# A change to a kernel

A Trainium2 kernel in Tile. Each change is traced through the code before it is run; then its result is given, and at the end why.

## The inputs

From the reference program:

~~~python
D_MODEL = 2048
BATCH = 1
SEQ = 512
DEPTH = 1
DEC_BATCH = 8
DEC_SEQ = 8
PAST_LEN = 512
PAGE_SIZE = 128
RET_HEADS = 4
RET_DK = 256
RET_DV = 256
RET_WIDTH = RET_HEADS * RET_DV
RET_CHUNK = 128
NSA_HEADS = 16
NSA_KV = 4
NSA_REP = NSA_HEADS // NSA_KV
HEAD_DIM = 64
NSA_WIDTH = NSA_HEADS * HEAD_DIM
CMP_LEN = 32
CMP_STRIDE = 16
CMP_HIDDEN = 256
SEL_BLK = 64
SEL_TOPK = 16
WINDOW = 512
WIN_QBLK = 128
SEL_QBLK = 32
SCALE = HEAD_DIM ** -0.5
D_MIX = RET_WIDTH + NSA_WIDTH
SPLITS = (RET_HEADS * RET_DK, RET_HEADS * RET_DK, RET_WIDTH, RET_WIDTH, NSA_WIDTH, 6 * NSA_KV * HEAD_DIM, 3 * NSA_HEADS)
D_IN = sum(SPLITS)
D_FF = 5632
CONV_W = 3
EPS = 1e-6
kernel_name = 'retnet_nsa_hymba_convffn_step'
_drawn_inputs = setup_inputs
def setup_inputs(seed: int = 0) -> dict:
    key = jax.random.key(seed)
    ks = iter(jax.random.split(key, 32))
    def nrm(shape, scale):
        return jax.random.normal(next(ks), shape, jnp.float32) * scale
    n_pages = PAST_LEN // PAGE_SIZE
    n_used = DEC_BATCH * n_pages
    n_pool = n_used + max(1, n_used // 4)
    win_buf = min(WINDOW, PAST_LEN)
    L = DEPTH
    return {
        'x_prompt': nrm((BATCH, SEQ, D_MODEL), 1.0),
        'x_sample': nrm((DEC_BATCH, DEC_SEQ, D_MODEL), 1.0),
        'cache_kv': nrm((L, n_pool, PAGE_SIZE, 4, NSA_KV, HEAD_DIM), 1.0),
        'cache_win': nrm((L, DEC_BATCH, win_buf, 2, NSA_KV, HEAD_DIM), 1.0),
        'state_ret': nrm((L, DEC_BATCH, RET_HEADS, RET_DK, RET_DV), 0.5),
        'state_conv': nrm((L, DEC_BATCH, CONV_W - 1, 2 * D_FF), 1.0),
        'page_table': jax.random.permutation(next(ks), n_pool)[:n_used].reshape(DEC_BATCH, n_pages).astype(jnp.int32),
        'g_attn': 1.0 + nrm((L, D_MODEL), 0.1),
        'w_in': nrm((L, D_MODEL, D_IN), D_MODEL ** -0.5),
        'q_norm': 1.0 + nrm((L, HEAD_DIM), 0.1),
        'k_norm_cmp': 1.0 + nrm((L, HEAD_DIM), 0.1),
        'k_norm_slc': 1.0 + nrm((L, HEAD_DIM), 0.1),
        'k_norm_win': 1.0 + nrm((L, HEAD_DIM), 0.1),
        'cmp_pe': nrm((L, 2, CMP_LEN, HEAD_DIM), 0.5),
        'cmp_w1': nrm((L, 2, CMP_LEN, HEAD_DIM, CMP_HIDDEN), (CMP_LEN * HEAD_DIM) ** -0.5),
        'cmp_b1': nrm((L, 2, CMP_HIDDEN), 0.01),
        'cmp_w2': nrm((L, 2, CMP_HIDDEN, HEAD_DIM), CMP_HIDDEN ** -0.5),
        'cmp_b2': nrm((L, 2, HEAD_DIM), 0.01),
        'ret_gn': 1.0 + nrm((L, RET_HEADS, RET_DV), 0.1),
        'w_out': nrm((L, D_MIX, D_MODEL), D_MIX ** -0.5),
        'g_ffn': 1.0 + nrm((L, D_MODEL), 0.1),
        'w_up': nrm((L, D_MODEL, 2 * D_FF), D_MODEL ** -0.5),
        'conv_w': nrm((L, CONV_W, 2 * D_FF), CONV_W ** -0.5),
        'conv_b': nrm((L, 2 * D_FF), 0.01),
        'w_down': nrm((L, D_FF, D_MODEL), D_FF ** -0.5),
    }
def setup_inputs(seed=0):
    import zlib
    import numpy as np
    out = dict(_drawn_inputs(seed))
    spreads = {}
    factors = {'q_norm': 3.494, 'k_norm_cmp': 8.0, 'cmp_b1': 8.0, 'cmp_b2': 8.0, 'conv_b': 8.0}
    for name, (base, spread) in spreads.items():
        noise = np.random.default_rng([zlib.crc32(name.encode()), seed]).standard_normal(out[name].shape)
        drawn = base * np.exp(spread * noise) if base else spread * noise
        out[name] = __import__('jax').numpy.asarray(drawn.astype(out[name].dtype))
    for name, factor in factors.items():
        out[name] = (out[name] * factor).astype(out[name].dtype)
    return out
~~~

## The kernel

This version passes the check below. Parts that the changes do not touch are left out, as marked.

~~~python
from collections import deque
from contextlib import ExitStack
import numpy as np
import concourse.bass as bass
from concourse import mybir
from concourse.bass import ds
F32 = mybir.dt.float32
F32R = mybir.dt.float32r
I32 = mybir.dt.int32
AF = mybir.ActivationFunctionType
ALU = mybir.AluOpType
AX = mybir.AxisListType
PSUM = bass.MemoryType.PSUM
DRAM = bass.MemoryType.DRAM
NT = 576
NP = 512
HB = 288
# ... lines 18 to 22 left out
PSB = {"fa": 4, "zp": 2}
# ... lines 24 to 26 left out
class Stream:
# ... lines 28 to 41 left out
    def add(self, key, ap, shape, sub):
        if key not in self.raws:
            self.raws[key] = (ap, shape)
            self.raw_order.append(key)
        self.chunks.append((key, sub))
        self.last_use[key] = len(self.chunks) - 1
        return len(self.chunks) - 1
# ... lines 49 to 51 left out
        t = self.k.wpool.tile([128] + list(shape), F32, name="raw", tag="raw", bufs=self.raw_bufs)
# ... lines 53 to 67 left out
        src = sub(self.raw_tiles[key])
# ... lines 69 to 90 left out
    def get(self, j):
        if j >= self.prepped:
            self.prep_to(j + 1)
        if j >= self.split:
            self._lo()
        return self.parts.pop(j)
# ... lines 97 to 101 left out
class Clock:
    def __init__(self):
        self.at = {"pe": 0.0, "dve": 0.0, "act": 0.0, "pool": 0.0, "sync": 0.0}
# ... lines 105 to 107 left out
    def issue(self, eng, outs, ins, cost, dma=0.0):
# ... lines 109 to 111 left out
        for x in ins:
            t = max(t, self.written.get(x, -1e9) + 180)
        for x in outs:
            t = max(t, self.read.get(x, -1e9) + 180)
        self.at[eng] = t + cost
# ... lines 117 to 119 left out
        for x in ins:
            self.read[x] = max(self.read.get(x, 0.0), end)
# ... lines 122 to 136 left out
    def ready(self, *tiles):
        return max([self.written.get(t.tensor.name, 0.0) for t in tiles], default=0.0)
# ... lines 139 to 186 left out
class ActCost:
    def __init__(self):
        self.table = None
    def __call__(self, f, a, kw):
        fn = a[2] if len(a) > 2 else kw.get("func")
        c = 1.0 * _n(a[0]) + (110 if kw.get("accum_out") is not None else 10)
# ... lines 193 to 205 left out
class Pool:
    def __init__(self, pool, clock, bufs):
        self.pool, self.clock, self.bufs, self.rings = pool, clock, bufs, {}
    def tile(self, shape, dtype, name, tag=None, bufs=None):
        kw = {} if bufs is None else {"bufs": bufs}
        t = self.pool.tile(shape, dtype, name=name, **({} if tag is None else {"tag": tag}), **kw)
        ring = self.rings.setdefault(tag or name, deque())
        ring.append(t.tensor.name)
        if len(ring) > (bufs or self.bufs):
            old, c = ring.popleft(), self.clock
            c.read[t.tensor.name] = max(c.read.get(old, 0.0), c.written.get(old, 0.0))
        return t
class Thread:
    def __init__(self, gen, time, last):
        self.gen, self.time, self.last, self.eng, self.done = gen, time, last, "pe", False
class Kern:
    def __init__(self, tc, a):
# ... lines 223 to 227 left out
        self.slots = {}
        self.held = set()
    def pool(self, es, name, bufs=1, **kw):
# ... lines 231 to 239 left out
        while not all(t.done for t in ths):
            yield WAIT
    def step(self, th):
        k = self.clock
        while True:
# ... lines 245 to 269 left out
            elif isinstance(d, tuple):
# ... lines 271 to 315 left out
    def split_ps(self, hi, lo, src, p):
        self.held.add(p.tensor.name)
        return self.spawn(self._split(hi, lo, src, p), first=True)
    def split_sb(self, hi, lo, src):
        return self.spawn(self._split(hi, lo, src), first=True)
    def _split(self, hi, lo, src, p=None):
# ... lines 322 to 338 left out
    def ps(self, tag):
        if tag == "zp":
            t = self.psum.tile([128, 1024], F32, name=tag, tag=tag, bufs=PSB[tag])
            self.slots.setdefault(tag, deque(maxlen=PSB[tag])).append(t.tensor.name)
            return t
        i = min(range(PSB[tag]), key=lambda i: self.bank_free(tag, i))
        t = self.psum.tile([128, 512], F32, name=tag, tag=f"{tag}{i}", bufs=1)
        self.slots[tag, i] = t.tensor.name
        return t
    def bank_free(self, tag, i):
        s = self.slots.get((tag, i))
        if s is None:
            return i - 10.0
        if s in self.held:
            return 1e18
        return max(self.clock.read.get(s, 0.0), self.clock.written.get(s, 0.0))
    def slot_free(self, tag):
        if tag == "fa":
            return min(self.bank_free(tag, i) for i in range(PSB[tag]))
        s = self.slots.get(tag, ())
        if len(s) < PSB[tag]:
            return 0.0
        return max(self.clock.read.get(s[0], 0.0), self.clock.written.get(s[0], 0.0))
    def want(self, tag, hold=False):
# ... lines 363 to 366 left out
        if hold:
            self.held.add(t.tensor.name)
        return t
    def done(self, t):
        self.held.discard(t.tensor.name)
    def zp(self):
        free = self.slot_free("zp")
        t = self.ps("zp")
        self.clock.read[t.tensor.name] = free
        return t
    @staticmethod
    def halves(ps):
        return ps.rearrange("p (a b) -> p a b", a=2)[:, :, :HB]
# ... lines 380 to 384 left out
    def gemm(self, tiles, on_kt=None, before=None, ahead=None):
        outs = [self.zp() for _ in tiles]
        nq = len(tiles[0][0])
        for q in range(nq):
            parts = [self.st.get(t[0][q]) for t in tiles]
            for i in range(4):
                if before:
                    before(tiles[0][2][4 * q + i])
                for t, o, (hi, lo) in zip(tiles, outs, parts):
# ... lines 394 to 402 left out
                    for n, (w, x, m) in enumerate(passes):
                        for h in range(2):
                            self.mm(o[:m, 512 * h:512 * h + HB], w[:, i, :m], x[:, HB * h:HB * h + HB],
# ... lines 406 to 460 left out
        p = self.ps("fa")
# ... lines 462 to 464 left out
        p = self.ps("fa")
# ... lines 466 to 492 left out
    def x_tile(self, kt):
# ... lines 494 to 496 left out
        p = self.ps("fa")
        for t in range(4):
            self.tr(p[:, 128 * t:128 * t + 128], x[:, t, 128 * i:128 * i + 128])
        if i == 0:
            if self.px:
                self.done(self.px)
            self.px = self.ps("fa")
            self.held.add(self.px.tensor.name)
# ... lines 505 to 522 left out
        src, o = (x[:, t], self.ss[:, t, b:b + 1]) if t < 4 else (d, self.ssd[:, b:b + 1])
# ... lines 524 to 536 left out
    def x_rstd(self, r):
        p = self.ps("fa")
        for t in range(4):
            self.tr(p[:, 128 * t:128 * t + 128], r[:, t:t + 1].to_broadcast([128, 128]))
        self.act(self.rstd[:, :NP], p)
        pd = self.ps("fa")
        self.tr(pd[:, :64], r[:64, 4:5].to_broadcast([64, 128]))
        self.act(self.rstd[:, NP:], pd[:, :64])
# ... lines 545 to 549 left out
    def ev(self, ps, M=128, scale=None):
        z = self.z()
        r = self.h2(self.rstd[:M])
# ... lines 553 to 558 left out
    def gates_done(self, ps):
# ... lines 560 to 564 left out
        tt(z[:48], z[:48], self.rstd[:48], ALU.mult)
# ... lines 566 to 633 left out
    def kv_done(self, kind, gp, ps):
# ... lines 635 to 643 left out
        elif kind in ("k_cmp", "v_cmp"):
# ... lines 645 to 892 left out
    def att_group(self, pool, st, g, dc, blk):
# ... lines 894 to 896 left out
        def load(kind, n):
# ... lines 898 to 901 left out
            elif kind == "q":
# ... lines 903 to 914 left out
        for i, (kind, n) in enumerate(items):
# ... lines 916 to 926 left out
            elif kind == "q":
# ... lines 928 to 1053 left out
    def att_values(self, pool, st, g, r, half, spans, P, m, ths):
# ... lines 1055 to 1118 left out
        if all(st.get((("mix", g, i), "n")) == 4 for i in range(2)):
# ... lines 1120 to 1232 left out
        add = lambda c0, c1, col: self.nc.vector.tensor_tensor_reduce(
            out=P[:, pc + c0:pc + c1], in0=p[:, c0:c1], in1=bias[:, pc + c0:pc + c1], scale=1.0,
            scalar=-3e38, op0=ALU.add, op1=ALU.max, accum_out=m[:, col:col + 1])
# ... lines 1236 to 1442 left out
        of = pool.tile([128, 2, NP], F32, name="of", tag="of")
# ... lines 1444 to 1621 left out
    def xload(self, ot, pool, tags):
        if ot < 16:
            x = pool.tile([128, NT], F32, name="xr", tag=tags[ot % 2])
            self.nc.sync.dma_start(out=x, in_=self.xT[ot])
            return x
    def part_done(self, ot, ps, x):
        h = self.z("hx")
        self.nc.vector.tensor_tensor(self.h2(h), self.halves(ps), self.h2(x), ALU.add)
        self.nc.gpsimd.dma_start(out=self.xT[ot], in_=h)
    def out_done(self, ot, ps, x):
        nc = self.nc
        i = ot % 8
        h = x
        nc.vector.tensor_tensor(self.h2(h), self.halves(ps), self.h2(x), ALU.add)
        nc.gpsimd.dma_start(out=self.xT[ot], in_=h)
        X = self.z("X")
        nc.vector.scalar_tensor_tensor(X, h, self.vec[:, 16 + ot:17 + ot], self.rstd, op0=ALU.mult, op1=ALU.mult)
# ... lines 1639 to 1644 left out
        first, second = X[:, :HB], X[:, HB:]
        parts = {}
        if ot < 8:
            t = self.z("T12")
            self.sub(t[:, :HB], second, first)
            parts = {"B11": first, "T1": t[:, :HB]}
            self.halfway = X, t
        else:
            X0, t = self.halfway
            u = self.z("T34")
            self.sub(t[:, HB:], second, t[:, :HB])
            self.sub(u[:, HB:], first, t[:, HB:])
            self.sub(u[:, :HB], second, X0[:, HB:])
            parts = {"B21": first, "T4": u[:, HB:], "T2": t[:, HB:], "B22": second, "T3": u[:, :HB]}
            if ot == 15:
                parts = {n: parts[n] for n in ("T4", "B21", "T2", "T3", "B22")}
                square()
        for n, src in parts.items():
            self.act(self.B[n][0][i // 4][:, i % 4], src)
        def rest():
# ... lines 1665 to 1667 left out
            if ot < 15:
                square()
        self.rest = rest
    def second_norm(self):
        def use(i, r):
            c, r = (slice(NP, NT), r[:, 64:128]) if i else (slice(0, NP), r)
            self.nc.vector.tensor_copy(self.rstd[:, c], r)
        yield from self.norms([self.ssq], NT, self.ones, 2048, use, self.xroot)
    def ffn_consts(self):
        nc, a = self.nc, self.a
        pool = self.fpool
        self.cw = pool.tile([128, 4, 88], F32, name="cw", tag="cw")
        for j in range(4):
# ... lines 1681 to 1686 left out
            nc.vector.tensor_copy(self.cw[:, j], p[:, :88])
            yield 0
        self.prev = pool.tile([128, 88, 16], F32, name="prev", tag="prev")
        src = self.rows_by_tile.rearrange("f r p -> (f r) p")
        for i in range(11):
# ... lines 1692 to 1696 left out
            nc.vector.tensor_copy(self.prev[:, 8 * i:8 * i + 8].rearrange("p a b -> p (a b)"), p[:, :128])
            yield 0
    PRODUCTS = {"P1": ("A11", "B11", 0), "P6": ("S2", "T2", 1), "P5": ("S1", "T1", 2), "P7": ("S3", "T3", 1),
                "P2": ("A12", "B21", 0), "P3": ("S4", "B22", 2), "P4": ("A22", "T4", 1)}
    ORDER = ("P1", "P6", "P5", "P7", "P2", "P3", "P4")
    ORDER0 = ("P1", "P4", "P2", "P5", "P6", "P3", "P7")
    PLACES = {"A22": (0, 8), "A12": (2,), "A21": (4, 10), "S2": (6,)}
# ... lines 1704 to 1706 left out
        src = self.w_up[1024 * k:1024 * k + 1024, c:c + 128].rearrange("(k p) c -> p k c", p=128)
        if name == "A11":
            t = self.wpool.tile([128, 8, 128], F32, name="raw", tag="raw", bufs=2)
# ... lines 1710 to 1718 left out
    def wsum(self, f, name):
        w = self.W
        out, x, y, op = {"S1": ("A21", "A21", "A22", ALU.add), "S2": (None, "S1", "A11", ALU.subtract),
                         "S3": ("A11", "A22", "S2", ALU.subtract), "S4": ("S2", "A12", "S2", ALU.subtract)}[name]
# ... lines 1723 to 1729 left out
        for src in self.W[f, self.PRODUCTS[self.sequence(f)[i]][0]]:
# ... lines 1731 to 1734 left out
        for n, (hi, src) in enumerate(self.parts):
# ... lines 1736 to 1749 left out
    def bank(self, b):
        return self.Z[b][:, :HB]
    def u_part(self, s, half, src):
        tt = self.nc.vector.tensor_tensor
        U, r = self.U[s], self.rstd
        if half == 0:
            tt(U[:, 2:2 + HB], src, r[:, :HB], ALU.mult)
        else:
            n = NP - HB
            tt(U[:, 2 + HB:2 + NP], src[:, :n], r[:, HB:NP], ALU.mult)
# ... lines 1760 to 1762 left out
    def u_prev(self, f, s):
        d = self.U[s][:, NP + 2:FW].rearrange("p (b i) -> p b i", i=10)
        self.nc.gpsimd.tensor_copy(d[:, :, 0:2], self.prev[:, 44 * s + f].rearrange("p (b r) -> p b r", b=8))
    def copies(self, f, i):
        p = self.sequence(f)[i]
        if p == "P1":
            z = self.z("su")
            self.s1, self.u2 = z[:, :HB], z[:, HB:]
            self.s = self.s1
            self.act(self.s1, self.bank(0))
        elif p == "P4" and f == 0:
            z = self.z("s4")
            self.s, self.p4 = z[:, :HB], z[:, HB:]
            self.act(self.p4, self.bank(1))
        elif p == "P5" and f == 0:
            self.c5 = self.z("c5")[:, :HB]
            self.act(self.c5, self.bank(2))
    def evict(self, f, i):
# ... lines 1781 to 1784 left out
        elif p == "P6":
            tt(self.u2, self.bank(1), self.s, ALU.add)
        elif p == "P7":
            u3 = self.z("u3")[:, :HB]
# ... lines 1789 to 1796 left out
        elif p == "P2":
            self.u_part(0, 0, self.bank(0))
            self.u_prev(f, 0)
        elif p == "P3":
            tt(self.u2, self.bank(2), self.u2, ALU.add)
            self.u_part(0, 1, self.u2)
        elif p == "P4":
            tt(self.s1, self.bank(1), self.s1, ALU.add)
            self.u_part(1, 0, self.s1)
    def tap(self, f, s):
        U, c, w = self.U[s], 44 * s + f, self.cw
        self.act(self.C[s], U[:, 2:FW], AF.Identity, scale=w[:, 2, c:c + 1], bias=w[:, 3, c:c + 1])
    def taps(self, f, s):
        t, U, c, w = self.C[s], self.U[s], 44 * s + f, self.cw
        for j in range(2):
            self.nc.vector.scalar_tensor_tensor(t, U[:, j:j + FW - 2], w[:, j, c:c + 1], t, op0=ALU.mult, op1=ALU.add)
    def gate(self, f):
        nc = self.nc
        A, B = self.C
        g = self.z("g")
        nc.vector.tensor_tensor(g[:, :NP], A[:, :NP], B[:, :NP], ALU.mult)
        d = lambda t: bass.AP(tensor=t.tensor, offset=t[:, NP + 2:NP + 3].offset, ap=[t.ap[0], [10, 8], [1, 8]])
        nc.vector.tensor_tensor(g[:, NP:NT].rearrange("p (b t) -> p b t", b=8), d(A), d(B), ALU.mult)
        nc.gpsimd.dma_start(out=self.gd[:, f], in_=g)
    def keep_tail(self, f, s):
        U = self.U[s]
        if f % 7 == 0:
            self.cst[s] = self.fpool.tile([128, 18, 7], F32, name="cst", tag=f"cst{s}", bufs=1)
        tail = bass.AP(tensor=U.tensor, offset=U[:, NP:NP + 1].offset, ap=[U.ap[0], [10, 9], [1, 2]])
        self.nc.gpsimd.tensor_copy(self.cst[s][:, :, f % 7].rearrange("p (k r) -> p k r", r=2), tail)
    def convolve(self, f, i):
        if f < 0:
            return
        if i == 0:
            self.tap(f, 0)
        elif i == 1:
            self.tap(f, 1)
            self.taps(f, 0)
            for s in range(2):
                self.keep_tail(f, s)
            if f % 7 == 6 or f == 43:
                for s in range(2):
                    self.spawn(self.tails(f, s))
        elif i == 2:
            self.act(self.C[0], self.C[0], AF.Silu)
        elif i == 3:
            self.taps(f, 1)
        elif i == 4:
            self.gate(f)
    LATE = {0: ((0, "S1"),), 1: ((0, "S2"),), 2: ((0, "S3"),), 3: ((0, "S4"),), 5: ((1, "S1"),), 6: ((1, "S2"),)}
    SUMS = {0: ((0, "S3"),), 2: ((0, "S4"),), 5: ((1, "S1"),), 6: ((1, "S2"),)}
    LOADS = {1: ("A11",), 2: ("A21", "A22"), 4: ("A12",)}
    def before_slot(self, f, i):
        parts = self.parts
        after = (f, i - 1) if i else (f - 1, 6)
# ... lines 1852 to 1854 left out
        elif i == 6:
            self.st.prep_to(2)
        if after[0] >= 0:
            self.copies(*after)
            if i == 4 or i == 0:
                self.evict(*after)
        if n[0] < 44:
            self.second_parts()
        if after[0] >= 0 and i not in (0, 4):
            self.evict(*after)
        self.convolve(f - 1, i)
        for df, name in (self.SUMS if f else self.LATE).get(i, ()):
            if f + df < 44:
                self.wsum(f + df, name)
        if f < 43:
            for name in self.LOADS.get(i, ()):
                self.weights(f + 1, name)
        elif i in (1, 4):
            self.st.load()
        return parts
    def tails(self, f, s):
        nc, a = self.nc, self.a
        n = f % 7 + 1
        yield self.cst[s]
        p = yield from self.want("fa", hold=True)
        self.tr(p[:126, :128], self.cst[s].rearrange("p k j -> p (k j)"))
        t = self.z("ct")[:126, :128]
        yield "act", p
        self.act(t, p[:126, :128])
        self.done(p)
        d = self.dram(f"ct{f}{s}", (126, 128))
        nc.gpsimd.dma_start(out=d, in_=t)
        cols = slice((44 * s + f - n + 1) * 128, (44 * s + f + 1) * 128)
        d = d.rearrange("(k j) p -> k j p", j=7)[:, :n]
        for rows, dst in ((slice(0, 2), a["conv_prompt"][0, 0]),
                          (slice(2, 18), a["conv_sample"][0].rearrange("b r c -> (b r) c"))):
            nc.gpsimd.dma_start(out=dst[:, cols].rearrange("k (j p) -> k j p", p=128), in_=d[rows])
    def operand(self, name, n, half):
        return self.bpool.tile([128, 4, HB], F32R, name=name + n, tag=f"{name}{n}{half}")
    def load_first(self, h):
        hi, lo = [self.operand(("B11", "T2")[h], n, 0) for n in "hl"]
        x = lo.bitcast(F32)
        self.nc.sync.dma_start(out=x, in_=self.gd[:, 0:4, HB * h:HB * h + HB])
        self.gs.append((hi, lo))
        return [lambda: self.split(hi, lo, x)]
    def build(self, c):
        names = [name for _, name, _ in (self.PRODUCTS[p] for p in self.ORDER)]
        B = self.B = {name: [self.operand(name, n, c % 2) for n in "hl"] for name in names}
        x = {name: B[name][1].bitcast(F32) for name in names}
        k = 8 * c - 4
        for name, kt, h in (("B11", k, 0), ("T1", k, 1), ("B22", k + 4, 1), ("B21", k + 4, 0)):
            self.nc.sync.dma_start(out=x[name], in_=self.gd[:, kt:kt + 4, HB * h:HB * h + HB])
        first = lambda n, c, src: self.act(B[n][0][:, c], src)
        second = lambda n, c, src: self.sub(B[n][1][:, c], src, B[n][0].bitcast(F32)[:, c])
        todo, t = [], {}
        def temp(n, c, p, q):
            t[n] = self.z("t")[:, :2 * HB].rearrange("p (k c) -> p k c", k=2)
            self.sub(t[n], p, q)
            first(n, c, t[n])
        def steps(c):
            b11, b12, b21, b22 = [x[n][:, c] for n in ("B11", "T1", "B21", "B22")]
            yield lambda: temp("T3", c, b22, b12)
            yield lambda: (temp("T1", c, b12, b11), second("T3", c, t["T3"]))
            yield lambda: (temp("T2", c, b22, t["T1"]), second("T1", c, t["T1"]))
            yield lambda: (second("T2", c, t["T2"]), self.sub(t["T2"], b21, t["T2"]), first("T4", c, t["T2"]))
            yield lambda: second("T4", c, t["T2"])
        for c in (slice(0, 2), slice(2, 4)):
            todo += steps(c)
        al = slice(0, 4)
        todo[8:8] = [lambda: (first("B11", al, x["B11"]), first("B21", al, x["B21"]))]
        todo += [lambda: (second("B11", al, x["B11"]), first("B22", al, x["B22"])),
                 lambda: second("B21", al, x["B21"]), lambda: second("B22", al, x["B22"])]
        return todo, B
    def down_weights(self, n, part):
        if n >= 40:
            return
        r, c = 512 + 1024 * (n // 8), 256 * (n % 8) + 128 * part
        src = self.w_down[r:r + 1024, c:c + 128].rearrange("(k p) c -> p k c", p=128)
        if part == 0:
            t = self.wpool.tile([128, 8, 128], F32, name="raw", tag="raw", bufs=2)
            self.nc.sync.dma_start(out=t, in_=src)
            self.V[n, "A11"], self.V[n, "A12"] = t[:, :4], t[:, 4:]
        else:
# ... lines 1938 to 1943 stand in the diff
        if n >= 40:
            return
        v = self.V
        out, x, y, op = {"S1": ("A21", "A21", "A22", ALU.add), "S2": (None, "S1", "A11", ALU.subtract),
                         "S3": ("A11", "A22", "S2", ALU.subtract), "S4": ("S2", "A12", "S2", ALU.subtract)}[name]
        v[n, name] = v[n, out] if out else self.vblock(name.lower())
        self.nc.vector.tensor_tensor(v[n, name], v[n, x], v[n, y], op)
    def down_first(self, t):
        if t < 280:
            src = self.V[t // 7, self.PRODUCTS[self.ORDER[t % 7]][0]]
            hi = self.wpool.tile([128, 4, 128], F32R, name="whi", tag="whi", bufs=4)
            self.act(hi, src)
            self.vs[t] = hi, src
    def down_second(self, t):
        if t < 280:
            hi, src = self.vs[t]
            lo = self.wpool.tile([128, 4, 128], F32R, name="wlo", tag="wlo", bufs=4)
            self.sub(lo, src, hi.bitcast(F32))
            self.vs[t] = hi, lo
    def down_product(self, t, B):
        _, name, bank = self.PRODUCTS[self.ORDER[t % 7]]
        first = t % 7 < 3
        o = self.bank(bank)
        hi, lo = self.vs.pop(t)
        bhi, blo = B[name]
        for n, (w, x) in enumerate(((hi, bhi), (hi, blo), (lo, bhi))):
            for kt in range(4):
                self.mm(o, w[:, kt], x[:, kt], first and n == 0 and kt == 0, n == 2 and kt == 3, skip_group_check=True)
                if kt % 2:
                    self.pump()
    def down_evict(self, t):
        n, p = t // 7, self.ORDER[t % 7]
        c, j = n // 8, n % 8
        add = lambda out, x: self.nc.vector.tensor_tensor(out, x, out, ALU.add)
        Y = self.Y[j] if j < 7 else None
        bank = self.bank(self.PRODUCTS[p][2])
        a, b = [[self.hT[2 * j + m][:, HB * h:HB * h + HB] for h in range(2)] for m in range(2)]
        if p == "P1":
            if Y is None:
                for x in (a[1], b[1], b[0]):
                    add(x, bank)
            elif c == 0:
                self.act(Y, bank)
            else:
                add(Y, bank)
            return
        add({"P6": a[1], "P3": a[1], "P5": b[1], "P7": b[1], "P2": a[0], "P4": b[0]}[p], bank)
        if c == 4:
            if p in ("P6", "P5", "P2") and j < 7:
                add({"P6": a[1], "P5": b[1], "P2": b[0]}[p], Y)
            elif p in ("P3", "P4"):
                self.spawn(self.store_y(2 * j + (p == "P4")))
    def load_h(self, ot):
        t = self.hT[ot] = self.place(ot, name="hT")
        self.nc.sync.dma_start(out=t, in_=self.xT[ot])
    def store_y(self, ot):
        nc, a = self.nc, self.a
        h = self.hT[ot]
        p = yield from self.want("fa")
        for t in range(4):
            self.tr(p[:, 128 * t:128 * t + 128], h[:, 128 * t:128 * t + 128])
        yt = self.z("yt")[:, :512].rearrange("p (a b) -> p a b", a=4)
        self.act(yt, p.rearrange("p (a b) -> p a b", a=4))
        yield 0
        p = yield from self.want("fa")
        self.tr(p[:64, :128], h[:, NP:NT])
        yd = self.z("yd")[:64, :128]
        nc.vector.tensor_copy(yd, p[:64, :128])
        c = slice(128 * ot, 128 * ot + 128)
        nc.sync.dma_start(out=a["y_prompt"][0, :, c].rearrange("(t p) c -> p t c", p=128), in_=yt)
        nc.sync.dma_start(out=a["y_sample"].rearrange("b t d -> (b t) d")[:, c], in_=yd)
        yield 0
    def run(self):
        tc, nc, a = self.tc, self.nc, self.a
        with ExitStack() as es:
            pool = lambda n: self.pool(es, n)
            self.dpool = es.enter_context(tc.tile_pool(name="scr", bufs=1, space=DRAM))
            self.psum = es.enter_context(tc.tile_pool(name="ps", bufs=1, space=PSUM))
            self.cpool = pool("consts")
            self.wpool = pool("w")
# ... lines 2024 to 2056 left out
            self.rstd = self.cpool.tile([128, NT], F32, name="rstd")
            with ExitStack() as xs:
# ... lines 2059 to 2067 left out
                def before(kt):
# ... lines 2069 to 2076 left out
                    elif kt % 4 == 2:
# ... lines 2078 to 2105 left out
            for n, (p, ids) in enumerate(jobs):
# ... lines 2107 to 2114 left out
                elif p[0] == "gates":
                    self.add_post(self.gates_done(ps))
                elif p[0] == "q":
                    self.add_post(self.q_done(p[1], ps))
                else:
                    self.add_post(self.ret_done(p[1], *p[2], ps))
            x = [self.xload(ot, pp, ("cos", "sin")) for ot in range(2)]
            for ot in range(16):
                ps, = self.gemm([(outs[0][ot], 128, list(range(8, 16)), self.mixs)], before=self.mixed)
                self.part_done(ot, ps, x.pop(0))
                x.append(self.xload(ot + 2, pp, ("cos", "sin")))
            self.drain()
            mid.close()
            lower.close()
            self.finish(es, late, w_down)
    def background(self):
        yield from self.compress()
        yield from self.attend()
        yield from self.decode()
        yield from self.retention()
    def finish(self, es, outs, w_down):
        nc, a = self.nc, self.a
        self.fpool = self.pool(es, "ffn", side="right")
        self.bpool = self.pool(es, "big", side="right")
        self.spawn(self.ffn_consts())
        self.cst, self.ssq, self.W = [None, None], None, {}
        self.B = {name: [[self.operand(name, n, half) for half in range(2)] for n in "hl"]
                  for _, name, _ in self.PRODUCTS.values()}
        order = [o for i in range(8) for o in (i, i + 8)]
        def xload(n):
            if n < 16:
                x = self.z("xr")
                nc.sync.dma_start(out=x, in_=self.xT[order[n]])
                return x
        def free(kt):
            if kt == 0:
                self.weights(0, "A11")
                self.weights(0, "A22")
            elif kt in (1, 2):
                self.weights(0, ("A12", "A21")[kt - 1])
            elif kt == 6:
                self.U = [self.place(12 + s, (128, FW), "u") for s in range(2)]
                for U in self.U:
                    nc.gpsimd.memset(U[:, 0:2], 0.0)
            elif kt == 7:
                self.C = [self.place(14 + s, (128, FW - 2), "C") for s in range(2)]
                self.first_parts(0, 0)
                self.second_parts()
        def later(kt):
            if kt == 4 and self.rest:
                self.rest()
                self.rest = None
        x, self.rest = xload(0), None
        for n, ot in enumerate(order):
            last = n == 15
            ps, = self.gemm([(outs[ot], 128, list(range(8)), self.mixs)],
                            on_kt=lambda kt: (later(kt), last and free(kt)), before=self.mixed)
            nx = xload(n + 1)
            self.out_done(ot, ps, x)
            x = nx
        self.rest()
        norm = self.spawn(self.second_norm(), first=True)
        self.Z = [self.zp(), self.zp(), self.ps("fa")]
        self.held.add(self.Z[2].tensor.name)
        self.gs, self.hT = [], {}
        self.gd = self.dram("gd", (128, 44, NT))
        self.st = Stream(self, 2, 4)
        downs = self.add_down(w_down, 0)
        self.w_down = w_down
        win = a["win_sample"].rearrange("l b t k g d -> (l b) t (k g d)")
        todo = []
        for f in range(44):
            for i in range(7):
                if f == 0 and i == 3:
                    self.until(lambda: norm.done and not self.threads)
                parts = self.before_slot(f, i)
                if i > 3 and todo:
                    todo.pop(0)()
                self.product(f, i, parts)
                if f == 43 and i in (0, 1):
                    todo += self.load_first(i)
            if 2 <= f < 18:
                b, t = (f - 2) // 2, 252 * (f % 2)
                nc.gpsimd.dma_start(out=win[b, t:t + 252],
                                    in_=a["cache_win"][0, b, 8 + t:260 + t].rearrange("t k g d -> t (k g d)"))
# ... lines 2200 to 2207 stand in the diff
    def down(self, downs):
        for ot in range(2):
            self.load_h(ot)
        self.V, self.vs = {}, {}
        Y4 = self.fpool.tile([128, 4, HB], F32, name="Y4", tag="prev")
        Y1 = self.fpool.tile([128, HB], F32, name="Y1", tag="cw")
        self.Y = [Y4[:, i] for i in range(4)] + [self.rstd[:, :HB], self.rstd[:, HB:], Y1]
        todo, B = self.build(1)
        for ot in range(16):
            hi, lo = self.st.get(downs[ot])
            o = self.zp()
            for kt in range(4):
                for n, (w, x) in enumerate(((hi, 0), (lo, 0), (hi, 1))):
                    for h in range(2):
                        self.mm(o[:, 512 * h:512 * h + HB], w[:, kt], self.gs[h][x][:, kt],
                                kt == 0 and n == 0, kt == 3 and n == 2)
# ... lines 2224 to 2265 stand in the diff
        ids = []
        for o2 in range(8):
            ap = w[512 * c:512 * c + 512, 256 * o2:256 * o2 + 256].rearrange("(k p) c -> p k c", p=128)
            for s in range(2):
                ids.append(self.st.add(("down", c, o2), ap, (4, 256), lambda t, s=s: t[:, :, 128 * s:128 * s + 128]))
        return ids
def constants():
    f = np.float32
    c = {"c_ident": np.eye(128, dtype=f)}
    ls = np.arange(128, dtype=f) * (f(1) / f(127))
    ls[-1] = 1
    inv = f(1) / np.power(10000.0, ls.astype(np.float64)).astype(f)
    pos = np.concatenate([np.arange(NP), np.tile(NP + np.arange(8), 8)]).astype(f)
    ang = (pos[None] * inv[:, None]).astype(f).astype(np.float64)
    c["c_cos"], c["c_sin"] = np.cos(ang).astype(f), np.sin(ang).astype(f)
    q = np.arange(128)[:, None]
    d = q - (np.arange(512)[None] - 384)
    c["c_dist"] = np.where(d >= 0, d, 1e33).astype(f)
    n = np.arange(32)
    d = (128 * np.arange(4)[None, :, None] + q[:, :, None]) - (16 * n + 31)[None, None, :]
    c["c_distc"] = np.where((d >= 0) & (n < 31)[None, None, :], d, 1e33).astype(f)
    c["c_blk"] = (np.arange(128)[:, None] // 32 == np.arange(4)[None]).astype(f)
    slope = np.repeat(np.exp2(-8.0 * np.arange(1, 17) / 16).astype(f), 8)[:, None]
    t = np.tile(np.arange(8), 16)[:, None]
    pages, new = 512 + t - np.arange(512)[None], t - np.arange(8)[None]
    cm = 512 + t - (16 * n + 31)[None]
    b = lambda dist, ok: np.where(ok, -slope * dist.astype(f), f(-1e30)).astype(f)
    c["c_bdec"] = np.concatenate([b(pages, pages >= 0), b(new, new >= 0), b(cm, (cm >= 0) & (n < 31)[None]),
                                  b(new, new >= 0), b(pages, pages < 512)], 1)
    g = np.array(GAM)
    d = np.arange(512)[None] - np.arange(128)[:, None]
    c["c_dret"] = np.stack([np.where(d >= 0, x ** np.maximum(d, 0).astype(np.float64), 0.0) for x in g]).astype(f)
    r = np.arange(128)
    zeta = np.stack([np.stack([x ** (511.0 - (128 * j + r)) for j in range(4)] + [x ** (7.0 - r % 8)], 1)
                     for x in g], 1)
    bm = ((r % 64)[:, None] // 8 == np.arange(8)[None])
    i = np.arange(64)
    xi = np.broadcast_to(np.stack([x ** (i % 8 + 1.0) for x in g])[None], (128, 4, 64))
    same = (i[:, None] // 8 == i[None] // 8) & (i[None] >= i[:, None])
    dm = np.stack([np.where(same, x ** np.maximum(i[None] - i[:, None], 0).astype(np.float64), 0.0) for x in g], 1)
    dm = np.concatenate([dm, dm])
    c["c_ret"] = np.concatenate([zeta.reshape(128, 20), bm.reshape(128, 8), xi.reshape(128, 256),
                                 dm.reshape(128, 256)], 1).astype(f)
    return {k: np.ascontiguousarray(v) for k, v in c.items()}
_INS = ['x_prompt', 'x_sample', 'cache_kv', 'cache_win', 'state_ret', 'state_conv', 'page_table', 'g_attn', 'w_in',
        'q_norm', 'k_norm_cmp', 'k_norm_slc', 'k_norm_win', 'cmp_pe', 'cmp_w1', 'cmp_b1', 'cmp_w2', 'cmp_b2',
        'ret_gn', 'w_out', 'g_ffn', 'w_up', 'conv_w', 'conv_b', 'w_down']
_OUTS = [('y_prompt', (1, 512, 2048)), ('y_sample', (8, 8, 2048)), ('kv_prompt', (1, 1, 512, 4, 4, 64)),
         ('kv_sample', (1, 8, 8, 4, 4, 64)), ('win_prompt', (1, 1, 512, 2, 4, 64)),
         ('win_sample', (1, 8, 512, 2, 4, 64)), ('ret_prompt', (1, 1, 4, 256, 256)),
         ('ret_sample', (1, 8, 4, 256, 256)), ('conv_prompt', (1, 1, 2, 11264)), ('conv_sample', (1, 8, 2, 11264))]
def kernel(**inputs):
    import concourse.bacc as _bacc
    import concourse.tile as _tile
    from concourse.bass_utils import run_bass_kernel_spmd as _run
    nc = _bacc.Bacc("TRN2", target_bir_lowering=False, num_devices=1, dynamic_dma_scratch_size=8192)
    arrays, aps = {}, {}
    for name, x in [(n, np.ascontiguousarray(inputs[n])) for n in _INS] + list(constants().items()):
        arrays[name] = x
        aps[name] = nc.dram_tensor(name, x.shape, mybir.dt.from_np(x.dtype), kind="ExternalInput").ap()
    for name, shape in _OUTS:
        aps[name] = nc.dram_tensor(name, shape, F32, kind="ExternalOutput").ap()
    with _tile.TileContext(nc) as tc:
        Kern(tc, aps).run()
    r = _run(nc, [arrays], core_ids=[0])
    return tuple(r.results[0][name] for name, _ in _OUTS)
~~~

## The check

Each version is built for the chip and then run in the instruction-level simulator with its race detector on. The run must end, and the outputs must be finite and agree with the reference within bounds. A version can fail by a data race, a semaphore race, a deadlock, NaN or inf, wrong values, a read of memory that it has not written, or a refusal by the build. The simulator fills memory that was never written with NaN and refuses most reads of bytes that still belong to an earlier tile. Tile gives a tile its slot at its first write; tiles of one tag take their slots in the order in which the code first writes them, while other ready work may be reordered; a deadlock over slots is found when the kernel is built. The race detector takes semaphore waits and drains, with what follows from them, as order. Queue order serves between TensorE's matmuls and transposes, except in the row-tile case below; on another engine it does not order a compute instruction's write after an earlier compute instruction's read, whatever the distance. It also counts as data races, when nothing orders them, two engines on one PSUM bank and 32-partition quadrant, reads included; two matmuls from different row tiles of one tiling mode into one bank and quadrant; and two Pool instructions in which different Q7 cores both read or both write the same 16 partitions, the cores being counted from each operand's start partition. A wait on an engine's compute instruction covers its earlier compute instructions. Most reads of SBUF or PSUM bytes last written under another tensor's name are refused, padding included.

## Change 1, to the kernel above

~~~diff
--- before.py
+++ after.py
@@ -1938,6 +1938,8 @@
             for k in range(2):
                 t = self.V[n, f"A2{k + 1}"] = self.vblock(f"a2{k + 1}")
                 self.nc.sync.dma_start(out=t, in_=src[:, 4 * k:4 * k + 4])
+            t = self.V[n, "S1"] = self.V[n, "A21"]
+            self.nc.gpsimd.dma_start(out=t, in_=src[:, 4:], accum_op=ALU.add)
     def vblock(self, name):
         return self.z(name)[:, :512].rearrange("p (k c) -> p k c", k=4)
     def down_sum(self, n, name):
@@ -2200,8 +2202,6 @@
         while todo:
             todo.pop(0)()
         self.evict(43, 6)
-        for i in range(5):
-            self.convolve(43, i)
         self.done(self.Z[2])
         self.down(downs)
         self.drain()
@@ -2224,42 +2224,48 @@
                     if n < 2:
                         self.pump()
             self.st.prep_to(downs[ot] + 5)
+            for i in ((0, 1), (2, 3, 4))[ot] if ot < 2 else ():
+                self.convolve(43, i)
             h = self.h2(self.hT[ot])
             self.nc.vector.tensor_tensor(h, self.halves(o), h, ALU.add)
             if ot + 2 < 16:
                 self.load_h(ot + 2)
             if 0 < ot < 15:
                 todo.pop(0)()
-            if ot == 11:
-                self.down_weights(0, 1)
-            elif ot == 13:
-                self.down_weights(0, 0)
-            elif ot == 14:
-                self.down_sum(0, "S1")
-                self.down_first(0)
-                self.down_sum(0, "S2")
-                self.down_second(0)
-                self.down_first(1)
-        self.down_second(1)
-        self.Z = [self.zp(), self.zp(), self.ps("fa")]
-        self.held.add(self.Z[2].tensor.name)
+            if ot in (11, 12):
+                self.down_weights(ot - 11, 1)
+            elif ot in (13, 14):
+                self.down_weights(ot - 13, 0)
+        self.down_sum(0, "S2")
+        for t in range(2):
+            self.down_first(t)
+        self.down_second(0)
+        A, C = self.zp(), self.ps("fa")
+        bs = self.zp(), self.ps("fa")
+        for t in (C, bs[1]):
+            self.held.add(t.tensor.name)
         for t in range(280):
             n, i = t // 7, t % 7
             if t % 56 == 0 and t:
                 B = nextB
-            if t % 56 == 0 and t < 224:
-                todo, nextB = self.build(2 + t // 56)
+            if i == 6:
+                self.down_sum(n + 1, "S2")
             self.down_first(t + 2)
             if t:
                 self.down_evict(t - 1)
-            self.down_second(t + 2)
-            for m, name in {0: ((n, "S3"),), 2: ((n, "S4"),), 4: ((n + 1, "S1"),), 5: ((n + 1, "S2"),)}.get(i, ()):
+            if i == 0:
+                self.Z = [A, bs[n % 2], C]
+            self.down_second(t + 1)
+            for m, name in {0: ((n, "S3"),), 2: ((n, "S4"),)}.get(i, ()):
                 self.down_sum(m, name)
+            if t % 56 == 0 and t < 224:
+                todo, nextB = self.build(2 + t // 56)
             if n % 8 and i in (3, 6) and todo:
                 todo.pop(0)()
-            if i == 1:
-                self.down_weights(n + 1, 1)
-                self.down_weights(n + 1, 0)
+            if i == 5:
+                self.down_weights(n + 2, 0)
+            elif i == 6:
+                self.down_weights(n + 2, 1)
             self.down_product(t, B)
         self.down_evict(279)
     def add_down(self, w, c):
~~~

### Trace

1. The diff, hunk by hunk.
- Hunk 1, `down_weights` part 1: `V[n,"S1"]` becomes an alias of the `a21` tile, and a GpSimd DMA with `accum_op=ALU.add` adds `src[:, 4:]` (the A22 rows) into it.
- Hunk 2, `finish`: the five `convolve(43, i)` calls go.
- Hunk 3a, `down`: those calls return at `ot` 0 (i = 0, 1) and `ot` 1 (i = 2, 3, 4), after `build(1)`. They touch `U`, `C`, `cw`, `cst` and `gd[:, 43]`.
- Hunk 3b: weights for n = 0 and 1 are loaded at `ot` 11 to 14 (tiles `raw`, `a21`, `a22`). The first parts move behind the loop.
- Hunk 3c: PSUM becomes `A` (zp), `C` (fa) and `bs` (zp, fa), with `Z[1] = bs[n % 2]`.
- Hunk 3d: `build` moves later in the trip, S2 is formed at i = 6, `down_second` runs one ahead and weights are loaded two ahead.

2. The accumulating DMA. It is issued on GpSimd, and the Trainium skill ("DMA: Bandwidth & Descriptors") gives accumulate to that queue only, so the instruction is legal. The same page warns that an accumulate beside another access of its bytes loses writes unless it waits for the earlier DMA. Here both DMAs write one Tile tile, so Tile puts a semaphore wait between the sync load of `a21` and the add. `src[:, 4:]` is [128, 4, 128], the shape of the block. S1 = A21 + A22 as before, and A21 alone appears in no entry of `PRODUCTS`. The values are unchanged.

3. Does `gd[:, 43]` arrive before it is read? `build(c)` reads `kt` from 8c − 4 to 8c + 3. `build(1)` covers columns 4 to 11. Only `build(5)`, at t = 168, covers 36 to 43. `gate(43)` is traced at `ot` = 1, long before that, so the read follows its writer.

4. What the moved `convolve(43, ·)` reads. At `ot` = 0, `tap(43, 0)` reads `w[:, 2, c:c + 1]` of `self.cw` with c = 43, and `tap(43, 1)` reads c = 87. `taps` reads `cw` at `ot` 0 and 1. These reads now come after `Y1 = self.fpool.tile([128, HB], F32, name="Y1", tag="cw")`. Does `Y1` take the slot too early? Tile gives the slot at the first write. `Y1` is `Y[6]`, first written by `self.act(Y, bank)` for n = 6, at t = 43. All `cw` reads are traced before that, so the write waits for their release and no cycle forms. `Y4` (tag `prev`) is safe because `u_prev` last runs inside `evict`, before `down`.

5. `U` and `C` against `hT`. `free` makes `self.place(12 + s, (128, FW), "u")` and `self.place(14 + s, ..., "C")`. `load_h(ot)` uses `self.place(ot, name="hT")`. At `ot` = 0 and 1 the loads issued are places 0 to 3. Places 12 to 15 are loaded at `ot` 10 to 13, after `gate(43)`. `PLACES` starts weight blocks at 0, 2, 4, 6, 8 and 10, which `convolve` does not read. The body of `place` is left out. On the printed lines, no reader of `U` or `C` follows its overwriter.

6. `tails(43, s)` is now spawned at `ot` = 0, after `self.done(self.Z[2])`. It holds one fa bank and releases it with `done(p)`. `pump` advances it during later `ot` trips. No conflict arises here.

7. Order of the Winograd operands. `ORDER` is P1 (A11), P6 (S2), P5 (S1), P7 (S3), P2 (A12), P3 (S4), P4 (A22). `down_first(t + 2)` at trip i needs the following, and at i = 2 A12 of n, which is loaded with A11:
- i = 5: A11 of n + 1. It is loaded at i = 5 of n − 1, or at `ot` 14 for n + 1 = 1.
- i = 6: S2 of n + 1, formed on the line just above.
- i = 0: S1 of n, from the DMA.
- i = 1: S3, formed at i = 0. It overwrites A11. `down_second` of 7n ran at t = 7n − 1, and S2 read A11 there, so A11 is free.
- i = 3: S4, formed at i = 2. It overwrites S2. `down_second(7n + 1)` ran at i = 0 and S3 read S2 at i = 0.
- i = 4: A22.

The prologue gives first(0), first(1) and second(0). Trip 0 adds second(1) before product(1). At t = 279 both guards return. Every operand has its writer earlier in the trace.

8. Slots of `whi` and `wlo`. At trip t, the hi tiles t, t + 1 and t + 2 are live, which is 3 of 4. The lo tiles t and t + 1 are live, which is 2 of 4.

9. Slots of `raw`, `bufs=2`. raw(0) is written at `ot` 13 and raw(1) at `ot` 14. raw(2) is written at t = 5 and needs the slot of raw(0). The last reads of raw(0) are S4 (t = 2) and `down_second(4)` (t = 3), both traced earlier. In general raw(n + 2) at i = 5 follows the last read of raw(n) at i = 3. The stream shares tag `raw`. Its eight raw tiles cover two chunks each, and `prep_to(downs[ot] + 5)` reaches chunk 15 at `ot` = 11 if `downs[0]` is 0. The stream's lo part of chunks 14 and 15 may be formed only in `get` through `_lo()`, at `ot` 14 and 15. If that part still reads the last raw tile, the ring holds stream raw 7 and raw(0), and raw(1) at `ot` 14 waits for the release of raw 7 at `ot` 15. That release needs nothing from raw(1), so the sync queue is delayed but no cycle appears. The bodies of `prep_to` and `_lo` are left out.

10. Slots of `z`. Part 1 for n + 2 is issued at i = 6. The last read of a22(n) is `down_second(7n + 6)` at i = 5, and S4(n) is read at i = 4. So at most two sets of `a21`/`a22` are live, plus S2(n + 1): five blocks, and `t` temporaries on top. The passing code also held `a22` of n together with the set of n + 1, from i = 1. In the prologue, four blocks now live from `ot` 12 where two did. The body of `z` is left out, so its ring depth cannot be counted.

11. PSUM. zp has 2 slots of 2 banks and fa has 4 banks. `A` and `bs[0]` take both zp slots after the last `o` is added. `C` and `bs[1]` hold two fa banks, leaving two for `store_y`. `C` is not yet held when `bs[1]` is chosen. Could both land on one tag with `bufs=1`? `bank_free` for `C`'s new name reads the clock. `self.psum` is a raw `tc.tile_pool`, so the new name has no entry and scores `max(0.0, 0.0)` = 0.0. Every other bank names an older tile with a positive read time, or scores 1e18 if held. `min` therefore picks `C`'s bank again. The existing `x_rstd` avoids this, because `p` is written before `pd` is chosen. Here nothing touches `C` between the two calls.

12. Following that through. `C` and `bs[1]` share tag `fa{i}` with one slot. `C` is first written by P5 at t = 2 and is used until the last group. `bs[1]` is first written by P6 of n = 1, at t = 8, and needs the slot that `C` holds. `C` is released only after t = 278. Its later evictions add into `hT` halves that follow the eviction of P6: `a[1]` takes P6 and then P3. P3's add from `C` at t = 13 depends on P6's add from `bs[1]` at t = 9. That closes a cycle on every schedule. The only escape is a bank scoring lower or tying at a lower index, and all four banks were used earlier with positive times.

13. Weighing. Steps 2 to 10 close, or rest on lines left out. Step 12 is a cycle over one PSUM slot that follows from printed lines, and it is found at build. The forecast is a deadlock.

Verdict before the run: it deadlocks (chance of passing: 10 in 100).

### Result

The version deadlocked.

~~~text
DeadlockException: Deadlock detected!
Tile raw_31265 (needed by I-31266, InstDMACopy from kernel.py::158) is waiting for a slot of tag 'raw' (without tag= or offset=, a tile's tag is its name) of pool 'w' (bufs=2); all of that tag's slots are held by raw_30983, raw_31132.
Tile fa_31022 (needed by I-31193, InstMatmult from kernel.py::158) is waiting for a slot of tag 'fa2' of pool 'ps' (bufs=1); all of that tag's slots are held by fa_31020.
If the tiles on a line above must be live at the same time, raise bufs= for their tag or give some of them another tag.
  line 2334, in kernel: with _tile.TileContext(nc) as tc:
~~~

## Trying a fix

Steps 11 and 12 found this fault. On the message's `fa2` line, holder `fa_31020` is likely `C`, and waiting `fa_31022` is `bs[1]`, first written by matmul I-31193. The `raw` line likely follows from that stall. `C` must be held before `bs[1]` is chosen.

~~~diff
--- before.py
+++ after.py
@@ -2242,7 +2242,7 @@
         self.down_second(0)
         A, C = self.zp(), self.ps("fa")
+        self.held.add(C.tensor.name)
         bs = self.zp(), self.ps("fa")
-        for t in (C, bs[1]):
-            self.held.add(t.tensor.name)
+        self.held.add(bs[1].tensor.name)
         for t in range(280):
             n, i = t // 7, t % 7
~~~

With `C` held, `bank_free` scores its bank 1e18, so `min` takes another bank for `bs[1]` and the cycle is gone. Two fa banks remain for `store_y`, which needs one at a time. The `raw` loads of n + 2 then wait only for `raw` readers already traced. The main risk is a second fault behind the first: the hidden depth of the `z` ring under five live blocks, or the accumulating DMA in the check. A pass is likely. Chance of passing: 79 in 100.

The patched version passed the check.

The patched version passed, so the deadlock is gone in the build and the simulator; it was not run on a chip. The patch cures the fault: `bs[1]` gets a bank of its own, and no order is added beyond what the change intended. It gives up nothing of the change. The `raw` loads and the `z` blocks are untouched, so the try's reading of the `raw` line as a consequence holds.

## Why change 1 failed

Two tiles that are live together need two slots. The rule comes from the code, where `bank_free` returns 1e18 only for a name in `held` and a bank just handed out otherwise scores 0.0 until its new tile is written, below every bank with a recorded use, and from the message, which asks for more `bufs` or another tag for such tiles. Before the change, `down` took only one long-lived `fa` tile, as the last entry of `self.Z`, and held it on the next line.

On a chip. The build stops while the instructions are being ordered, so no program exists and nothing reaches a chip.

The trace in hindsight. The forecast was right. Steps 11 and 12 decided it, with the cause that the message names for `fa2`. The add of P3 at t = 13 after the add of P6 at t = 9 recounts correctly, as do the operand trips of step 7. Step 11 assumed from left-out `Clock` lines that the other banks score above 0.0; the message confirms the double pick. Steps 5, 9 and 10 rested on the left-out `place`, `prep_to`, `_lo` and `z`. The patched version leaves the `raw` loads and the `z` use unchanged, which settles those doubts for the simulator and makes the `raw` line a consequence.

To carry over. When a change takes two long-lived tiles in a row from a helper that picks the least recently used one-slot tag, check that the first is marked held or written before the second is picked; otherwise both can land on one slot.
